# A change to a kernel

A Trainium2 kernel in Tile. Each change is traced through the code before it is run; then its result is given, and at the end why.

## The inputs

From the reference program:

~~~python
D_MODEL = 1024
BATCH = 1
SEQ = 512
DEPTH = 2
CHUNK = 64
N_MIXERS = 2
N_LAYERS_A = (DEPTH + 1) // 2
N_LAYERS_B = DEPTH // 2
A_HEADS = 8
A_HEAD_DIM = 64
A_V_DIM = 2 * A_HEAD_DIM
Q_BLOCK = 128
T5_BUCKETS = 32
T5_MAX_DIST = 1024
B_HEADS = 16
B_HEAD_DIM = D_MODEL // B_HEADS
LEFT_CHUNKS = 8
BAND = (LEFT_CHUNKS + 1) * CHUNK
MAX_REL = 256
N_EXPERTS = 16
N_GROUPS = 4
E_PER_GROUP = N_EXPERTS // N_GROUPS
TOPK_GROUPS = 1
TOP_K = 2
D_FF_EXPERT = 512
NORM_EPS = 1e-6
NEG_INF = -1e30
kernel_name = "hybrid_diffattn_chunkattn_grouped_moe"
_drawn_inputs = setup_inputs
def setup_inputs(seed: int = 0) -> dict:
    key = jax.random.key(seed)
    ks = jax.random.split(key, 24)
    D, F, E = D_MODEL, D_FF_EXPERT, N_EXPERTS
    nrm = lambda k, shape, s: jax.random.normal(k, shape, jnp.float32) * s
    gain = lambda k, shape: 1.0 + 0.02 * jax.random.normal(k, shape, jnp.float32)
    return {
        "x": nrm(ks[0], (BATCH, SEQ, D), 1.0),
        "c": nrm(ks[1], (BATCH, D), 1.0),
        "ada_w": nrm(ks[2], (DEPTH, D, 6 * D), 0.5 * D ** -0.5),
        "ada_b": nrm(ks[3], (DEPTH, 6 * D), 0.01),
        "norm_mix_g": gain(ks[4], (DEPTH, D)),
        "norm_ffn_g": gain(ks[5], (DEPTH, D)),
        "t5_bias": nrm(ks[6], (T5_BUCKETS, A_HEADS), 0.2),
        "a_w_qkv": nrm(ks[7], (N_LAYERS_A, D, 3 * D), D ** -0.5),
        "a_q_gain": gain(ks[8], (N_LAYERS_A, A_HEAD_DIM)),
        "a_k_gain": gain(ks[9], (N_LAYERS_A, A_HEAD_DIM)),
        "a_lambda": nrm(ks[10], (N_LAYERS_A, 4, A_HEAD_DIM), 0.1),
        "a_subln_g": gain(ks[11], (N_LAYERS_A, A_V_DIM)),
        "a_w_o": nrm(ks[12], (N_LAYERS_A, D, D), D ** -0.5),
        "b_w_qkv": nrm(ks[13], (N_LAYERS_B, D, 3 * D), D ** -0.5),
        "b_q_gain": gain(ks[14], (N_LAYERS_B, B_HEAD_DIM)),
        "b_k_gain": gain(ks[15], (N_LAYERS_B, B_HEAD_DIM)),
        "b_rel_bias": nrm(ks[16], (N_LAYERS_B, B_HEADS, 2 * MAX_REL + 1), 0.2),
        "b_w_o": nrm(ks[17], (N_LAYERS_B, D, D), D ** -0.5),
        "router_w": nrm(ks[18], (D, E), D ** -0.5),
        "router_bias": nrm(ks[19], (E,), 0.01),
        "moe_w_gate": nrm(ks[20], (DEPTH, E, D, F), D ** -0.5),
        "moe_w_up": nrm(ks[21], (DEPTH, E, D, F), D ** -0.5),
        "moe_w_down": nrm(ks[22], (DEPTH, E, F, D), F ** -0.5),
    }
def setup_inputs(seed=0):
    import zlib
    import numpy as np
    out = dict(_drawn_inputs(seed))
    spreads = {}
    factors = {'norm_mix_g': 4.612,
     'a_q_gain': 7.605,
     'a_k_gain': 5.93,
     'a_subln_g': 3.519,
     'b_q_gain': 8.0,
     'b_k_gain': 8.0,
     'b_rel_bias': 4.97}
    for name, (base, spread) in spreads.items():
        noise = np.random.default_rng([zlib.crc32(name.encode()), seed]).standard_normal(out[name].shape)
        drawn = base * np.exp(spread * noise) if base else spread * noise
        out[name] = __import__('jax').numpy.asarray(drawn.astype(out[name].dtype))
    for name, factor in factors.items():
        out[name] = (out[name] * factor).astype(out[name].dtype)
    return out
~~~

## The kernel

This version passes the check below. Parts that the changes do not touch are left out, as marked.

~~~python
import math
from contextlib import ExitStack
import numpy as np
import concourse.bass as bass
import concourse.tile as tile
from concourse import mybir
from concourse._compat import with_exitstack
F32 = mybir.dt.float32
F32R = mybir.dt.float32r
BF = mybir.dt.bfloat16
F16 = mybir.dt.float16
I32 = mybir.dt.int32
AF = mybir.ActivationFunctionType
OP = mybir.AluOpType
AX = mybir.AxisListType
PSUM = bass.MemoryType.PSUM
DRAM = bass.MemoryType.DRAM
D = 1024
S = 512
NT = S // 128
NE = 16
FF = 512
EPS = 1e-6
NEG = -1e30
RELW = 640
OOB = 1024.0
class Ring:
    def __init__(self, nc, pool, tag, bufs):
        self.nc, self.pool, self.tag, self.bufs = nc, pool, tag, bufs
        self.todo, self.ready, self.live = [], [], []
    def add(self, items):
        self.todo.extend(items)
        self.pump()
    def pump(self):
        while len(self.live) < self.bufs and self.todo:
            ap = self.todo.pop(0)
            t = self.pool.tile([128, 2048], F32, tag=self.tag, name=self.tag, bufs=self.bufs)
            self.nc.sync.dma_start(t.rearrange("p (a b) -> p a b", b=ap.shape[-1]), ap)
            self.ready.append(t)
            self.live.append([t, False])
    def take(self):
        return self.ready.pop(0)
    def done(self, t):
        for v in self.live:
            if v[0] is t:
                v[1] = True
        while self.live and self.live[0][1]:
            self.live.pop(0)
        self.pump()
def run_streams(streams):
    live = [[g, float(tot), 0.0] for g, tot in streams]
    while live:
        s = min(live, key=lambda v: v[2] / v[1])
        try:
            s[2] += next(s[0])
        except StopIteration:
            live.remove(s)
# ... lines 58 to 66 left out
):
    nc = tc.nc
    V, A, P, G = nc.vector, nc.scalar, nc.tensor, nc.gpsimd
    ctx.enter_context(tc.manual_schedule())
    const = ctx.enter_context(tc.tile_pool(name="const", bufs=1))
    small = ctx.enter_context(tc.tile_pool(name="small", bufs=3))
    dram = ctx.enter_context(tc.tile_pool(name="dram", bufs=1, space=DRAM))
    ringp = ctx.enter_context(tc.tile_pool(name="ring", bufs=1))
    psum = ctx.enter_context(tc.tile_pool(name="psum", bufs=1, space=PSUM))
    def bank(tag, bufs):
        return psum.tile([128, 512], F32, tag=tag, name=tag, bufs=bufs)
    def bc_row(ap, off, n):
        return bass.AP(tensor=ap.tensor, offset=ap.offset + off, ap=[[0, 128], [1, n]])
    def col(ap, off, p, n=1):
        return bass.AP(tensor=ap.tensor, offset=ap.offset + off, ap=[[n, p], [1, n]])
    def flip(b):
        v = b.rearrange("p (t i) -> p t i", i=128)
        return bass.AP(tensor=v.tensor, offset=v.offset + 127, ap=[list(v.ap[0]), list(v.ap[1]), [-1, 128]])
    bg = []
    def bg_step(n=1):
        for _ in range(n):
            if bg:
                bg.pop(0)()
    def rsqrt(n, src, scale, eps, later=False, out=None):
        m = small.tile([128, n], F32, tag="rq_m", name="rq_m")
        i = small.tile([128, n], I32, tag="rq_i", name="rq_i")
        y = small.tile([128, n], F32, tag="rq_y", name="rq_y") if out is None else out
        t = small.tile([128, n], F32, tag="rq_t", name="rq_t")
        ops = [
            lambda: V.tensor_scalar(m, src, scale, eps, op0=OP.mult, op1=OP.add),
            lambda: V.tensor_scalar(i, m.bitcast(I32), 1, None, op0=OP.logical_shift_right),
            lambda: V.tensor_scalar(y.bitcast(I32), i, -1, 0x5F3759DF, op0=OP.mult, op1=OP.add)]
        ops += 3 * [
            lambda: V.tensor_mul(t, y, m),
            lambda: V.scalar_tensor_tensor(t, t, -0.5, y, op0=OP.mult, op1=OP.mult),
            lambda: V.scalar_tensor_tensor(y, t, 1.5, y, op0=OP.add, op1=OP.mult)]
        if later:
            bg.extend(ops)
# ... lines 105 to 108 left out
    xs = const.tile([128, NT, D], F32)
    x_rows = x.rearrange("b (t p) d -> p (b t) d", p=128)
    for t in range(NT):
        nc.sync.dma_start(xs[:, t, :], x_rows[:, t, :])
    ccol = const.tile([128, 8], F32)
    G.dma_start(ccol, col(c, 0, 128, 8))
    R_A = 3
    ring = Ring(nc, ringp, "ring", R_A)
    def ada_item(l, g, j):
        return bass.AP(tensor=ada_w.tensor, offset=ada_w.offset + (l * D + j) * 6 * D + g * 2048,
                       ap=[[8 * 6 * D, 128], [2048, 1], [1, 2048]])
    def qkv_item(w, blk, q):
        return bass.AP(tensor=w.tensor, offset=w.offset + blk * D + q * 256,
                       ap=[[8 * 3 * D, 128], [3 * D, 8], [1, 256]])
    def wo_item(w, q):
        return bass.AP(tensor=w.tensor, offset=w.offset + q * 256 * D,
                       ap=[[D, 128], [128 * D, 2], [1, D]])
    BLOCKS = []
    for q in range(4):
        BLOCKS += [("qkv", 0, q), ("qkv", 1, q), ("qkv", 2, q)]
        if q == 2:
            BLOCKS.append(("wo", 0, 0))
    BLOCKS += [("wo", 0, 1), ("wo", 0, 2), ("wo", 0, 3)]
    ADA_SEQ = [(0, 1), (0, 2), (1, 0), (1, 1), (1, 2)]
    ada_list = [(l, g, j) for l, g in ADA_SEQ for j in range(8)]
    ada_after = [0, 4, 4] + [3] * 10 + [2, 0, 0]
    def w_item(l, b):
        kind, i, q = b
        if kind == "qkv":
            return qkv_item(a_w_qkv if l == 0 else b_w_qkv, i, q)
        return wo_item(a_w_o if l == 0 else b_w_o, q)
# ... lines 140 to 147 left out
    jp = const.tile([128, 128], I32)
    G.iota(jp, pattern=[[1, 128]], base=0, channel_multiplier=-1)
    ident = const.tile([128, 128], F32)
    V.tensor_scalar(ident, jp, 0.0, None, op0=OP.is_equal)
    before = const.tile([128, 128], F16)
    V.tensor_scalar(before, jp, 0.0, None, op0=OP.is_gt)
    ones_b = const.tile([128, 128], F16)
    V.memset(ones_b, 1.0)
    ones_f = const.tile([128, 1], F32)
    V.memset(ones_f, 1.0)
    slot1 = const.tile([128, 128], F16)
    G.iota(slot1, pattern=[[1, 128]], base=1, channel_multiplier=0,
           allow_small_or_imprecise_dtypes=True)
    lower = const.tile([128, 4, 4], F32)
    V.memset(lower, 0.0)
    for e in range(1, 4):
        V.memset(lower[:, e, 0:e], 1.0)
    tokid = const.tile([128, NT, NE], F32)
    G.iota(tokid, pattern=[[128, NT], [0, NE]], base=-int(OOB), channel_multiplier=1,
           allow_small_or_imprecise_dtypes=True)
    aux = const.tile([128, NT, NE, 2], F16)
    V.tensor_copy(aux[:, :, :, 0], tokid)
    rw = const.tile([128, 8, 32], F32)
    V.memset(rw, 0.0)
    rws = const.tile([128, 8, NE], F32)
    G.dma_start(rws, bass.AP(tensor=router_w.tensor, offset=router_w.offset,
                             ap=[[8 * NE, 128], [NE, 8], [1, NE]]))
    V.tensor_copy(rw[:, :, :NE], rws)
    rb = const.tile([128, NE], F32)
    G.dma_start(rb, bc_row(router_bias, 0, NE))
    gmix = const.tile([128, 2, 8], F32)
    gffn = const.tile([128, 2, 8], F32)
    for l in range(2):
        G.dma_start(gmix[:, l, :], col(norm_mix_g, l * D, 128, 8))
        G.dma_start(gffn[:, l, :], col(norm_ffn_g, l * D, 128, 8))
    qg = const.tile([128, 2, 2], F32)
    for l, (a, b) in enumerate(((a_q_gain, a_k_gain), (b_q_gain, b_k_gain))):
        for h in range(2):
            G.dma_start(qg[64 * h:64 * h + 64, l, 0:1], col(a, 0, 64))
            G.dma_start(qg[64 * h:64 * h + 64, l, 1:2], col(b, 0, 64))
    gain = const.tile([128, 2, 1], F32)
    V.scalar_tensor_tensor(gain, qg[:, :, 0:1], 0.125, qg[:, :, 1:2], op0=OP.mult, op1=OP.mult)
    lambda_init = 0.8 - 0.6 * math.exp(0.0)
    subg = const.tile([128, 128], F32)
    G.dma_start(subg, bc_row(a_subln_g, 0, 128))
    V.tensor_scalar(subg, subg, 1.0 - lambda_init, None, op0=OP.mult)
    lamb = const.tile([128, 4, 64], F32)
    G.dma_start(lamb, bc_row(a_lambda, 0, 256))
    lpr = const.tile([128, 2, 64], F32)
    lam2 = const.tile([128, 4], F32)
    V.tensor_mul(lpr[:, 0, :], lamb[:, 0, :], lamb[:, 1, :])
    V.tensor_mul(lpr[:, 1, :], lamb[:, 2, :], lamb[:, 3, :])
    V.tensor_reduce(lam2[:, 0:2], lpr, axis=AX.X, op=OP.add)
    A.activation(lam2[:, 2:4], lam2[:, 0:2], AF.Exp)
    nlam = const.tile([128, 1], F32)
    V.tensor_sub(nlam, lam2[:, 3:4], lam2[:, 2:3])
    V.tensor_scalar(nlam, nlam, -lambda_init, None, op0=OP.add)
    csil = const.tile([128, 8], F32)
    cth = const.tile([128, 8], F32)
    A.activation(cth, ccol, AF.Exp, scale=-1.0)
    V.tensor_scalar(cth, cth, 1.0, None, op0=OP.add)
    V.reciprocal(cth, cth)
    V.tensor_mul(csil, ccol, cth)
    modd = dram.tile([2, 6 * D], F32, name="modd")
    rowsA = dram.tile([8, RELW], F32, name="rowsA")
    rowsB = dram.tile([16, RELW], F32, name="rowsB")
    rset = tc.tile_pool(name="rset", bufs=1)
    with rset as rp:
        t5s = rp.tile([32, 8], F32)
        G.dma_start(t5s, t5_bias)
        oh = rp.tile([32, RELW], F32)
        G.dma_start(oh, t5_onehot)
        ra = rp.tile([8, RELW], F32)
        for o, n in ((0, 512), (512, 128)):
            b = bank("o", 1)
            P.matmul(b[0:8, :n], t5s, oh[:, o:o + n], start=True, stop=True)
            V.tensor_copy(ra[:, o:o + n], b[0:8, :n])
        G.dma_start(rowsA, ra)
        rbt = rp.tile([16, RELW], F32)
        G.dma_start(rbt[:, 256:RELW], bass.AP(tensor=b_rel_bias.tensor, offset=b_rel_bias.offset,
                                              ap=[[513, 16], [1, RELW - 256]]))
        V.tensor_copy(rbt[:, 0:256], rbt[:, 256:257].to_broadcast([16, 256]))
        G.dma_start(rowsB, rbt)
    wsp = ctx.enter_context(tc.tile_pool(name="wsp", bufs=4))
    def split_half(raw, k, scale=None, eng=V):
        s = slice(1024 * k, 1024 * k + 1024)
        hi = wsp.tile([128, 1024], F32R, tag="whi", name="whi")
        lo = wsp.tile([128, 1024], F32R, tag="wlo", name="wlo")
        if scale is not None:
            V.tensor_mul(raw[:, s], raw[:, s], scale)
        A.activation(hi, raw[:, s], AF.Copy)
        eng.tensor_sub(lo, raw[:, s], hi.bitcast(F32))
        return hi, lo
    mod_ps, adap = {}, []
    mcol = const.tile([128, 2, 4, 8], F32)
    pe_bg = []
    def cols(mr, outs):
        for k in range(2):
            cb = bank("tr", 2)
            for j in range(4):
                P.transpose(cb[0:64, 128 * j:128 * j + 128], mr[:, 4 * k + j:512:8], ident)
            for n, o, g in outs:
                for hf in range(2):
                    V.tensor_copy(o[64 * hf:64 * hf + 64, 4 * k:4 * k + 4], cb[0:64, 32 * (n + hf):512:128])
        for n, o, g in outs:
            if g is not None:
                V.scalar_tensor_tensor(o, o, 1.0, g, op0=OP.add, op1=OP.mult)
    def ada_chunk(l, g, j):
        t = ring.take()
        if j == 0:
            mod_ps[0] = bank("ada", 1)
            ab = adap[0].tile([128, 512], F32, tag="adab", name="adab", bufs=1)
            for n in range(4):
                G.dma_start(ab[32 * n:32 * n + 32, :],
                            bass.AP(tensor=ada_b.tensor,
                                    offset=ada_b.offset + l * 6 * D + g * 2048 + n * 512,
                                    ap=[[0, 32], [1, 512]]))
            mod_ps[1] = ab
        for n in range(4):
            P.matmul(mod_ps[0][32 * n:32 * n + 32, :], csil[:, j:j + 1].to_broadcast([128, 32]),
                     t[:, n * 512:n * 512 + 512], start=(j == 0), stop=(j == 7))
        ring.done(t)
        if j < 7:
            return
        mr = adap[0].tile([128, 512], F32, tag="modrow", name="modrow", bufs=1)
        V.tensor_add(mr, mod_ps[0], mod_ps[1])
        for n in ((), (0, 1), (2, 3))[g]:
            o = g * 2048 + n * 512
            G.dma_start(modd[l:l + 1, o:o + 512], mr[32 * n:32 * n + 1, :])
        outs = ([(0, mcol[:, l, 0, :], None), (2, mcol[:, l, 1, :], gmix[:, l, :])],
                [(2, mcol[:, l, 2, :], None)], [(0, mcol[:, l, 3, :], gffn[:, l, :])])[g]
        pe_bg.append(lambda: cols(mr, outs))
    ssq = const.tile([128, NT, 2], F32)
    def square(t, nb, sq):
        A.activation(sq, xs[:, t, 512 * nb:512 * nb + 512], AF.Square, accum_out=ssq[:, t, nb:nb + 1])
    def first_parts():
        raw = ring.take()
        parts = [split_half(raw, k, eng=G) for k in range(2)]
        ring.done(raw)
        return parts
    def mixer(l, on_x, before_tail, tail_side, first):
        st = ExitStack()
        att = st.enter_context(tc.tile_pool(name="att", bufs=1))
        adap.append(att)
        hst = ExitStack()
        htp = hst.enter_context(tc.tile_pool(name="htp", bufs=1, side="right"))
        hT_hi = htp.tile([128, 8, S], F32R, name="hT_hi")
        hT_lo = htp.tile([128, 8, S], F32R, name="hT_lo")
        xn = [htp.tile([128, D], F32, tag="big", name="big", bufs=4) for _ in range(NT)]
# ... lines 297 to 300 left out
        ss = small.tile([128, NT], F32, tag="ssq", name="ss")
        V.tensor_add(ss, ssq[:, :, 0], ssq[:, :, 1])
        rs = rsqrt(NT, ss, 1.0 / D, EPS)
        for t, b in enumerate(xn):
            if t % 2:
                A.activation(b, xs[:, t, :], AF.Copy, scale=rs[:, t:t + 1])
            else:
                V.tensor_scalar(b, xs[:, t, :], rs[:, t:t + 1], None, op0=OP.mult)
        if l == 0:
            for j in range(8):
                ada_chunk(0, 0, j)
            while pe_bg:
                pe_bg.pop(0)()
        state = {}
        def load_split(i):
            raw = ring.take()
            parts = []
            def piece(k):
                parts.append(split_half(raw, k, state["g1"] if BLOCKS[i][0] == "wo" else None))
                if k == 1:
                    ring.done(raw)
            return parts, piece
        cur = first or first_parts()
        state["cur"] = load_split(1)
        acc = [bank("mm", 2), bank("mm", 2), bank("s", 2), bank("s", 2)]
        raw0 = att.tile([128, NT, 256], F32, tag="g1", name="raw0", bufs=1)
        def acc_j(j):
            wh, wl = cur[j // 4]
            w = slice(256 * (j % 4), 256 * (j % 4) + 256)
            for t in range(NT):
                for i, (a, b) in enumerate(((hT_hi, wh), (hT_lo, wh), (hT_hi, wl))):
                    P.matmul(acc[t][:, :256], a[:, j, 128 * t:128 * t + 128], b[:, w],
                             start=(j == 0 and i == 0), stop=(j == 7 and i == 2))
        for j in range(8):
# ... lines 335 to 338 left out
            f = att.tile([128, 512], F32, tag="hf", name="hf", bufs=2)
            A.activation(hT_hi[:, j, :], b, AF.Identity, scale=sj, bias=bj)
            if j % 2:
                A.activation(f, b, AF.Identity, scale=sj, bias=bj)
            else:
                V.tensor_scalar(f, b, sj, bj, op0=OP.mult, op1=OP.add)
            V.tensor_sub(hT_lo[:, j, :], f, hT_hi[:, j, :].bitcast(F32))
            if j:
# ... lines 347 to 350 left out
        for t in range(NT):
            A.activation(raw0[:, t, :], acc[t][:, :256], AF.Copy)
        qkvT = {}
        Tt = {}
        oT = {}
        def load_T(p):
            if p > 7:
                return
            n = 1 if l == 0 else 2
            rows = rowsA if l == 0 else rowsB
            for i in range(n):
                t = att.tile([128, 512], F32, tag="T", name="T", bufs=4)
                G.dma_start(t, bass.AP(tensor=rows.tensor, offset=rows.offset + (n * p + i) * RELW + 1,
                                       ap=[[1, 128], [1, 512]]))
                G.memset(t[64:128, 448:512], NEG)
                Tt[p, i] = t
        def post_qk(i, q, raw):
            sq = htp.tile([128, NT, 256], F32, tag="big", name="big", bufs=4)
            A.activation(sq, raw, AF.Square)
            ss = small.tile([128, 16], F32, tag="ss", name="ss")
            bg.extend([lambda: None] * 4)
            bg.append(lambda: V.tensor_reduce(ss, sq.rearrange("p t (h d) -> p (t h) d", d=64),
                                              axis=AX.X, op=OP.add))
            r = rsqrt(16, ss, 1.0 / 64, EPS, later=True)
            v3 = raw.rearrange("p t (h d) -> p (t h) d", d=64)
            bg.append(lambda: V.tensor_mul(v3, v3, r[:, :, None].to_broadcast([128, 16, 64])))
            state["post"] = (i, q, raw)
        def main_block(n):
            kind, i, q = BLOCKS[n]
            parts, _ = state["cur"]
            nxt = load_split(n + 1) if n + 1 < len(BLOCKS) else None
            adas = []
            if l == 0:
                adas = [ada_list.pop(0) for _ in range(ada_after[n])]
# ... lines 385 to 390 left out
            def tick():
                nonlocal n_y
                n_y += 1
                bg_step(2)
                if pe_bg and n_y in (3, 5):
                    pe_bg.pop(0)()
                if side and n_y >= slots_[-len(side)] and n_y in slots_:
                    side.pop(0)()
            if kind == "qkv":
                raw = (att if i == 2 else htp).tile([128, NT, 256], F32, tag="v" if i == 2 else "big", name="raw",
# ... lines 401 to 447 left out
        def flush_post():
# ... lines 449 to 452 left out
            t_ = att.tile([128, 2, S], F32, tag="qT" if i == 0 else "kT", name="qkT", bufs=2)
# ... lines 454 to 463 left out
        def main_stream(ns):
            for n in ns:
                for k, cst in enumerate(main_block(n)):
                    yield cst
                    if k == (9 if BLOCKS[n][0] == "qkv" else 5):
                        flush_post()
        def att_stream(q):
            qT, kT, v = qkvT[q, 0], qkvT[q, 1], qkvT[q, 2]
            ohi = att.tile([128, 2, S], F32R, tag="ohi", name="ohi", bufs=2)
            olo = att.tile([128, 2, S], F32R, tag="olo", name="olo", bufs=2)
            oT[q] = (ohi, olo)
            ob = {}
            def scores(pr, qt):
                nk = 128 * (qt + 1)
                st_ = small.tile([128, 6], F32, tag="st", name="st")
# ... lines 479 to 485 left out
                for m in range(2):
                    T = Tt[2 * q + pr, 0 if l == 0 else m]
                    p = att.tile([128, 512], F32, tag="p", name="p", bufs=4)
# ... lines 489 to 496 left out
            def weigh(pr, qt, pl, st_):
# ... lines 498 to 501 left out
                if l == 0:
                    V.tensor_mul(st_[:, 5:6], st_[:, 5:6], nlam)
                    bg_step(1)
                    V.tensor_scalar(p1[:, :nk], p1[:, :nk], st_[:, 5:6], None, op0=OP.mult)
                    bg_step(1)
                    V.scalar_tensor_tensor(p0[:, :nk], p0[:, :nk], st_[:, 4:5], p1[:, :nk],
                                           op0=OP.mult, op1=OP.add)
                    return [p0]
                V.tensor_scalar(p0[:, :nk], p0[:, :nk], st_[:, 4:5], None, op0=OP.mult)
                V.tensor_scalar(p1[:, :nk], p1[:, :nk], st_[:, 5:6], None, op0=OP.mult)
                return pl
            def turn(pr, qt, pl):
                nk = 128 * (qt + 1)
                r = []
                for m, p in enumerate(pl):
                    b = bank("tr", 2)
                    for kt in range(qt + 1):
                        s = slice(128 * kt, 128 * kt + 128)
                        P.transpose(b[:, s], p[:, s], ident)
                    pT = att.tile([128, 512], F32, tag="pT", name="pT", bufs=3)
                    if m == 0:
                        A.activation(pT[:, :nk], b[:, :nk], AF.Copy)
                    else:
                        V.tensor_copy(pT[:, :nk], b[:, :nk])
                    r.append(pT)
                return r
            def values(pr, qt, pT):
                w = 128 // len(pT)
                if qt == 0:
                    ob[pr] = bank("o", 1)
                for m, p in enumerate(pT):
                    o = ob[pr][:, 128 * qt + w * m:128 * qt + w * m + w]
                    for kt in range(qt + 1):
                        P.matmul(o, p[:, 128 * kt:128 * kt + 128],
                                 v[:, kt, 128 * pr + w * m:128 * pr + w * m + w],
                                 start=(kt == 0), stop=(kt == qt))
            def finish_a(pr):
                on = att.tile([128, 4, 128], F32, tag="on", name="on", bufs=2)
                A.activation(on, ob[pr], AF.Copy)
                if l == 0:
                    s4 = small.tile([128, 4], F32, tag="s4", name="s4")
                    osq = att.tile([128, 4, 128], F32, tag="hf", name="hf", bufs=2)
# ... lines 544 to 551 left out
            def finish_b(ohi, olo, pr, on):
                bg_step(len(bg))
                b = bank("tr", 2)
                for t in range(NT):
                    P.transpose(b[:, 128 * t:128 * t + 128], on[:, t, :], ident)
                oh_ = ohi[:, pr, :].rearrange("p (t i) -> p t i", i=128)
                A.activation(oh_, flip(b), AF.Copy)
                V.tensor_sub(olo[:, pr, :].rearrange("p (t i) -> p t i", i=128), flip(b), oh_.bitcast(F32))
# ... lines 560 to 583 left out
        def att_cost():
            return 25.5
        idx = {b: n for n, b in enumerate(BLOCKS)}
        groups = []
        for q in range(4):
            groups.append([idx["qkv", i, q] for i in range(3)] + ([idx["wo", 0, 0]] if q == 2 else []))
        groups.append([idx["wo", 0, 1], idx["wo", 0, 2]])
        load_T(0)
        groups[0] = groups[0][1:]
        post_qk(0, 0, raw0)
        for n, ns in enumerate(groups):
            streams = [(main_stream(ns), 4 * 2600.0 * len(ns) * (1.25 if n == 4 else 1.0))]
            if 1 <= n <= 4:
                streams.append((att_stream(n - 1), att_cost()))
            if n == 1:
                state["g1"] = att.tile([128, D], F32, tag="g1", name="g1", bufs=1)
# ... lines 600 to 602 left out
            if n == 4:
                state["finish_b"](*state.pop("fin"))
            if n == 3:
                hst.close()
                before_tail()
        return st, main_stream([idx["wo", 0, 3]])
    def weights_items(l):
        def gu(w, e, h):
            return bass.AP(tensor=w.tensor, offset=w.offset + (l * NE + e) * D * FF + h * 4 * FF,
                           ap=[[8 * FF, 128], [FF, 4], [1, FF]])
        def dn(e, h):
            return bass.AP(tensor=moe_w_down.tensor,
                           offset=moe_w_down.offset + (l * NE + e) * D * FF + h * 2 * D,
                           ap=[[4 * D, 128], [D, 2], [1, D]])
        it = []
        for e in range(NE + 1):
# ... lines 619 to 627 left out
    R_M, R_N = 4, 5
    first = None
    for l in range(2):
        tp, mst = ExitStack(), ExitStack()
        hs = dram.tile([S, D], F32, name=f"hs{l}")
        yb = dram.tile([2 * S, D], F32, name=f"yb{l}")
        lgps = {}
        srw = small.tile([128, NE], F32, tag="srw", name="srw", bufs=2)
        rstd = small.tile([128, NT], F32, tag="rstd", name="rstd", bufs=2)
        T = {}
        def before_tail():
            T["ring"] = Ring(nc, mst.enter_context(tc.tile_pool(name="mring", bufs=1, side="right")), "mring", R_M)
            T["p"] = tp.enter_context(tc.tile_pool(name="trans", bufs=1, side="right"))
            T["ss"] = small.tile([128, NT], F32, tag="ssx", name="ssx")
            ring.add([a for _, a, w in items if w == 0])
            T["ring"].add([a for _, a, w in items if w == 1])
            if l == 0:
                ring.add([w_item(1, b) for b in BLOCKS])
# ... lines 646 to 648 left out
        def ring_of(w):
            return (ring, T["ring"], T.get("ring2"))[w]
# ... lines 651 to 664 left out
        def on_x(t):
            p = T["p"]
            bg_step(len(bg))
            if t == 0:
                T["rwa"] = p.tile([128, 8, 32], F32, name="rwa")
# ... lines 670 to 676 left out
            hT = p.tile([128, 8, 128], F32, tag="hTr", name="hTr", bufs=1)
            h = p.tile([128, D], F32, tag="h", name="h", bufs=2)
# ... lines 679 to 688 left out
            def rows():
                A.activation(h, xs[:, t, :], AF.Copy, scale=rstd[:, t:t + 1])
                nc.sync.dma_start(hs[128 * t:128 * t + 128, :], h)
# ... lines 692 to 695 left out
            T["lsb"] = p.tile([128, 128], F32, name="lsb")
# ... lines 697 to 705 left out
        mp = mst.enter_context(tc.tile_pool(name="moe", bufs=1))
# ... lines 707 to 709 left out
        sc = rt.tile(E4, F32, name="sc")
# ... lines 711 to 713 left out
        A.activation(sc, sc, AF.Exp, scale=-1.0)
        V.tensor_scalar(sc, sc, 1.0, None, op0=OP.add)
        V.reciprocal(sc, sc)
        sel = rt.tile(E4, F32, name="sel")
        V.tensor_tensor(sel, sc, rb[:, None, :].to_broadcast(E4), op=OP.add)
        s4 = sel.rearrange("p t (g e) -> p (t g) e", e=4)
        def beats(src, n):
            sh = [128, n, 4, 4]
            gt = rt.tile(sh, F16, name=f"gt{n}")
            eq = rt.tile(sh, F16, name=f"eq{n}")
            i0, i1 = src[:, :, None, :].to_broadcast(sh), src[:, :, :, None].to_broadcast(sh)
            rk = rt.tile([128, n, 4], F32, name=f"rk{n}")
            return rk, [
                lambda: V.tensor_tensor(gt, i0, i1, op=OP.is_gt),
                lambda: V.tensor_tensor(eq, i0, i1, op=OP.is_equal),
                lambda: V.tensor_tensor(eq, eq, lower[:, None, :, :].to_broadcast(sh), op=OP.mult),
                lambda: V.tensor_add(gt, gt, eq),
                lambda: V.tensor_reduce(rk, gt, axis=AX.X, op=OP.add)]
        pr6 = rt.tile([128, 16, 6], F32, name="pr6")
        gs = rt.tile([128, NT, 4], F32, name="gs")
# ... lines 734 to 749 left out
        top = rt.tile([128, 16, 4], F32, name="top")
        V.tensor_scalar(top, rk, 2.0, None, op0=OP.is_lt)
        rg_b = rkg.rearrange("p t g -> p (t g)")[:, :, None].to_broadcast([128, 16, 4])
        Mb = rt.tile(E4, F16, name="Mb")
# ... lines 754 to 760 left out
        posm = rt.tile(E4, F32, name="posm")
        ohk = {}
        def choice(k):
            r01 = rt.tile([128, 16, 4], F32, name=f"r{k}")
            ohk[k] = rt.tile(E4, F32, name=f"oh{k}")
            V.tensor_scalar(r01, rk, float(k), None, op0=OP.is_equal)
            V.scalar_tensor_tensor(ohk[k].rearrange("p t (g e) -> p (t g) e", e=4), rg_b, 0.0, r01,
                                   op0=OP.is_equal, op1=OP.mult)
# ... lines 769 to 772 left out
        idx = rt.tile([128, NE, 2], I32, name="idx")
        oneh = {}
        def slot_rows(e):
            o = oneh[e] = mp.tile([128, NT, 128], F16, tag="oneh", name="oneh", bufs=2)
            for t in range(NT):
                V.tensor_scalar(o[:, t, :], slot1, posm[:, t, e:e + 1], None, op0=OP.is_equal)
        def slot_index(e):
            b = bank("tr", 2)
            o = oneh.pop(e)
            for t in range(NT):
                P.matmul(b[:, 0:2], o[:, t, :], aux[:, t, e, :], start=(t == 0), stop=(t == NT - 1))
            V.tensor_scalar(idx[:, e, :], b[:, 0:2], OOB, None, op0=OP.add)
        HG = 3
        hgs = [mp.tile([128, D], F32, tag="hg", name="hg", bufs=HG) for i in range(HG)]
        for t in hgs:
            G.memset(t, 0.0)
        def gather(e):
            G.indirect_dma_start(out=hgs[e % HG], out_offset=None, in_=hs,
                                 in_offset=bass.IndirectOffsetOnAxis(ap=idx[:, e, 0:1], axis=0),
                                 bounds_check=S - 1, oob_is_err=False)
        scats = []
        def scatter(e, y):
            s = G.indirect_dma_start(out=yb, out_offset=bass.IndirectOffsetOnAxis(ap=idx[:, e, 1:2], axis=0),
                                     in_=y, in_offset=None, bounds_check=2 * S - 1, oob_is_err=False)
            for o in scats:
                tc.declare_no_dep(s.ins, o.ins, reason="each row is written by one expert")
            scats.append(s)
# ... lines 800 to 808 left out
        cmax = rt.tile([128, 1], F32, name="cmax")
        V.tensor_reduce(cmax, b2[:, 0:NE], axis=AX.X, op=OP.max)
        flag = rt.tile([1, 1], I32, name="flag")
        V.tensor_copy(flag, cmax[0:1, :])
        g2 = mp.tile([128, D], F32, name="g2")
        G.dma_start(g2, bc_row(modd, l * 6 * D + 5 * D, D))
        w12 = rt.tile([128, 3, NT], F32, name="w12")
        wt = rt.tile(E4, F32, name="wt")
        PAIR = (NE - 2, NE - 1)
        wsl = rt.tile([128, 2], F32, name="wsl")
        spread = {}
        def gate_weights():
            choice(0)
            for k in range(2):
                V.tensor_mul(wt, sc, ohk[k])
                V.tensor_reduce(w12[:, k, :], wt, axis=AX.X, op=OP.add)
            V.tensor_add(w12[:, 2, :], w12[:, 0, :], w12[:, 1, :])
            V.reciprocal(w12[:, 2, :], w12[:, 2, :])
            for k in range(2):
                V.tensor_mul(w12[:, k, :], w12[:, k, :], w12[:, 2, :])
        def pair_rows(e):
            o = mp.tile([128, NT, 128], F32, tag="oneh32", name="oneh32")
            for t in range(NT):
                V.tensor_scalar(o[:, t, :], slot1, posm[:, t, e:e + 1], None, op0=OP.is_equal)
            w = rt.tile([128, 2, NT], F32, tag="wpair", name="wpair")
            for k in range(2):
                V.tensor_mul(w[:, k, :], ohk[k][:, :, e], w12[:, k, :])
            V.tensor_add(w[:, 0, :], w[:, 0, :], w[:, 1, :])
            oneh[e] = o, w
        def pair_weight(e):
            o, w = oneh[e]
            b = bank("tr", 2)
            for t in range(NT):
                P.matmul(b[:, 0:1], o[:, t, :], w[:, 0, t:t + 1], start=(t == 0), stop=(t == NT - 1))
            i = e - PAIR[0]
            V.tensor_copy(wsl[:, i:i + 1], b[:, 0:1])
        def pair_cols(e):
            o, _ = oneh.pop(e)
            b = bank("tr", 2)
            for t in range(NT):
                P.transpose(b[:, 128 * t:128 * t + 128], o[:, t, :], ident)
            spread[e] = mp.tile([128, NT, 128], F32R, name=f"spread{e - PAIR[0]}")
            A.activation(spread[e], b, AF.Copy)
        hgT, gps, ups, he, heT = {}, {}, {}, {}, {}
        def turned(src, k, n):
            b = bank("tr", 2)
            for j in range(4):
                P.transpose(b[:, 128 * j:128 * j + 128], src[:, 4 * k + j:n * 128:n], ident)
            return b
        def t_rows(src, k, f):
            b = turned(src, k, 8)
            for j in range(4):
                A.activation(f[:, j, :], b[:, 128 * j:128 * j + 128], AF.Identity,
                             scale=mcol[:, l, 3, 4 * k + j:4 * k + j + 1],
                             bias=mcol[:, l, 2, 4 * k + j:4 * k + j + 1])
        def t_parts(src):
            hi = mp.tile([128, 8, 128], F32R, tag="hgTh", name="hgTh")
            lo = mp.tile([128, 8, 128], F32R, tag="hgTl", name="hgTl")
            for k in range(2):
                s = slice(4 * k, 4 * k + 4)
                f = mp.tile([128, 4, 128], F32, tag="hgTf", name="hgTf")
                t_rows(src, k, f)
                A.activation(hi[:, s, :], f, AF.Copy)
                V.tensor_sub(lo[:, s, :], f, hi[:, s, :].bitcast(F32))
            return hi, lo
        def t_mid(src, pool):
            d = pool.tile([128, 4, 128], F32, tag="heT", name="heT")
            A.activation(d, turned(src, 0, 4), AF.Copy)
            return d
        def three(o, lh, ll, wh, wl, first, last):
            for i, (a, b) in enumerate(((lh, wh), (ll, wh), (lh, wl))):
                P.matmul(o, a, b, start=(first and i == 0), stop=(last and i == 2))
        def half(lhs, tag):
            b = bank(tag, 2)
            for k in range(4):
                wh, wl = split_q.pop(0)
                for j in range(2):
                    w = slice(512 * j, 512 * j + 512)
                    three(b, lhs[0][:, 2 * k + j, :], lhs[1][:, 2 * k + j, :], wh[:, w], wl[:, w],
                          k == 0 and j == 0, k == 3 and j == 1)
                split_next()
            return b
        def act1(g, pool):
            t = pool.tile([128, FF], F32, tag="th", name="th", bufs=2 if pool is mp else 1)
            A.activation(t, g, AF.Tanh, scale=0.5)
            V.scalar_tensor_tensor(t, t, 1.0, g, op0=OP.add, op1=OP.mult)
            return t
        def act2(t, u, pool):
            V.scalar_tensor_tensor(t, t, 0.5, u, op0=OP.mult, op1=OP.mult)
            return t
        def evac_y(banks, pool):
            y = pool.tile([128, D], F32, tag="y", name="y", bufs=2 if pool is mp else 1)
            for nb in range(2):
                s = slice(512 * nb, 512 * nb + 512)
                V.tensor_mul(y[:, s], banks[nb], g2[:, s])
            return y
        def overflow():
            cv = nc.values_load(flag[0:1, 0:1], min_val=0, max_val=S)
            with tc.If(cv > 128):
                with tc.tile_pool(name="ovf", bufs=1, side="right") as op_:
                    pe4 = op_.tile([128, NT], F32, name="pe4")
                    ax4 = op_.tile([128, NT, 2], F16, name="ax4")
                    ps4 = op_.tile([128, NT], F32, name="ps4")
                    oho = op_.tile([128, NT, 128], F16, name="oho")
                    hgo = op_.tile([128, D], F32, name="hgo")
                    ixo = op_.tile([128, 2], I32, name="ixo")
                    G.memset(hgo, 0.0)
                    with tc.For_i(0, NE, 1) as ev:
# ... lines 917 to 920 left out
                        def chunk(i, h):
                            n = 2 if i == 2 else 4
                            w = op_.tile([128, 2048], F32, tag="wo", name="wo", bufs=2)
                            w = w.rearrange("p (a b) -> p a b", a=n)
                            nc.sync.dma_start(w, wsrc[i][:, n * h:n * h + n, :])
                            return w
                        for s in range(1, NT):
# ... lines 928 to 937 left out
                            hTo = op_.tile([128, 8, 128], F32, tag="hTo", name="hTo")
# ... lines 939 to 958 left out
        def add_rows():
            cp = cst.enter_context(tc.tile_pool(name="comb", bufs=1, side="right"))
            for t in range(NT):
                for k in range(2):
                    y = cp.tile([128, D], F32, name=f"yc{t}{k}")
                    nc.sync.dma_start(y, yb[k * S + 128 * t:k * S + 128 * t + 128, :])
                    bg.append(lambda t=t, k=k, y=y: add(t, k, y))
        def add(t, k, y):
            if k == 0:
                V.scalar_tensor_tensor(xs[:, t, :], y, w12[:, k, t:t + 1], xs[:, t, :], op0=OP.mult, op1=OP.add)
            else:
                A.activation(y, y, AF.Copy, scale=w12[:, k, t:t + 1])
                G.tensor_add(xs[:, t, :], xs[:, t, :], y)
        TILES = [(t, nb) for nb in range(2) for t in range(NT)]
        ysplit, cb = {}, {}
        def split_y(e, banks):
            i = e - PAIR[0]
            y = mp.tile([128, D], F32, tag="y", name="y", bufs=2)
            hi = wsp.tile([128, D], F32R, tag="whi", name="whi")
            lo = wsp.tile([128, D], F32R, tag="wlo", name="wlo")
# ... lines 979 to 986 left out
        def combine(e, tiles):
            for c in tiles:
                t, nb = c
                if e == PAIR[0]:
                    n = TILES.index(c) // 2
                    cb[c] = bank(("mm", "s", "tr", "o" if c == TILES[6] else "ada")[n], 2 if n < 3 else 1)
                for k in range(2):
                    P.matmul(cb[c], spread[e][:, t, :], ysplit[e][k][:, 512 * nb:512 * nb + 512],
                             start=(e == PAIR[0] and k == 0), stop=(e == PAIR[1] and k == 1))
        def next_slots(e):
# ... lines 997 to 1002 left out
            if e == 2:
                z = mp.tile([128, D], F32, tag="y", name="z", bufs=2)
# ... lines 1005 to 1012 left out
        T["ring2"] = Ring(nc, rst.enter_context(tc.tile_pool(name="mring2", bufs=1, side="right")), "mring2", R_N)
        T["ring2"].add([a for _, a, w in items if w == 2])
        hgT[0] = t_parts(hgs[0])
        for e in range(NE + 1):
# ... lines 1017 to 1027 left out
            if e:
                f = t_mid(he.pop(e - 1), mp)
                heT[e - 1] = [f]
                if e - 1 not in PAIR:
                    hi = mp.tile([128, 2, 128], F32R, tag="heTh", name="heTh")
                    lo = mp.tile([128, 2, 128], F32R, tag="heTl", name="heTl")
# ... lines 1034 to 1075 left out
        for c in TILES:
# ... lines 1077 to 1080 left out
            if l == 0:
                square(t, nb, mp.tile([128, 512], F32, tag="th", name="sq", bufs=2))
# ... lines 1083 to 1086 left out
def _t5_onehot():
    rel = np.arange(RELW) - S
    nb, mx = 16, 8
    n = np.abs(rel)
    nf = np.maximum(n, 1).astype(np.float32)
    large = mx + (np.log(nf / np.float32(mx)) / np.float32(math.log(1024 / mx)) * np.float32(nb - mx)).astype(np.int32)
    b = np.where(rel > 0, nb, 0) + np.where(n < mx, n, np.minimum(large, nb - 1))
    return (np.arange(32)[:, None] == b[None, :]).astype(np.float32)
_INS = ["x", "c", "ada_w", "ada_b", "norm_mix_g", "norm_ffn_g", "t5_bias",
# ... lines 1096 to 1098 left out
_OUTS = [((1, S, D), "float32")]
def kernel(**inputs):
# ... lines 1101 to 1107 left out
    for name in _INS + ["t5_onehot"]:
        a = np.ascontiguousarray(ins[name])
        arrays[f"in_{name}_dram"] = a
        args.append(nc.dram_tensor(f"in_{name}_dram", a.shape, mybir.dt.from_np(a.dtype),
                                   kind="ExternalInput").ap())
    for i, (shape, dtype) in enumerate(_OUTS):
        args.append(nc.dram_tensor(f"out_{i}_dram", shape, mybir.dt.from_np(np.dtype(dtype)),
# ... lines 1115 to 1120 left out
~~~

## The check

Each version is built for the chip and then run in the instruction-level simulator with its race detector on. The run must end, and the outputs must be finite and agree with the reference within bounds. A version can fail by a data race, a semaphore race, a deadlock, NaN or inf, wrong values, a read of memory that it has not written, or a refusal by the build. The simulator fills memory that was never written with NaN and refuses most reads of bytes that still belong to an earlier tile. Tile gives a tile its slot at its first write; tiles of one tag take their slots in the order in which the code first writes them, while other ready work may be reordered; a deadlock over slots is found when the kernel is built.

## Change 1, to the kernel above

~~~diff
--- before.py
+++ after.py
@@ -108,10 +108,16 @@
         return y
     xs = const.tile([128, NT, D], F32)
     x_rows = x.rearrange("b (t p) d -> p (b t) d", p=128)
+    ccol = const.tile([128, 8], F32)
+    nc.sync.dma_start(ccol, col(c, 0, 128, 8))
     for t in range(NT):
         nc.sync.dma_start(xs[:, t, :], x_rows[:, t, :])
-    ccol = const.tile([128, 8], F32)
-    G.dma_start(ccol, col(c, 0, 128, 8))
+    csil = const.tile([128, 8], F32)
+    cth = const.tile([128, 8], F32)
+    A.activation(cth, ccol, AF.Exp, scale=-1.0)
+    V.tensor_scalar(cth, cth, 1.0, None, op0=OP.add)
+    V.reciprocal(cth, cth)
+    V.tensor_mul(csil, ccol, cth)
     R_A = 3
     ring = Ring(nc, ringp, "ring", R_A)
     def ada_item(l, g, j):
@@ -167,9 +173,11 @@
            allow_small_or_imprecise_dtypes=True)
     aux = const.tile([128, NT, NE, 2], F16)
     V.tensor_copy(aux[:, :, :, 0], tokid)
+    rset = ExitStack()
+    rp = rset.enter_context(tc.tile_pool(name="rset", bufs=1))
     rw = const.tile([128, 8, 32], F32)
     V.memset(rw, 0.0)
-    rws = const.tile([128, 8, NE], F32)
+    rws = rp.tile([128, 8, NE], F32)
     G.dma_start(rws, bass.AP(tensor=router_w.tensor, offset=router_w.offset,
                              ap=[[8 * NE, 128], [NE, 8], [1, NE]]))
     V.tensor_copy(rw[:, :, :NE], rws)
@@ -191,9 +199,9 @@
     subg = const.tile([128, 128], F32)
     G.dma_start(subg, bc_row(a_subln_g, 0, 128))
     V.tensor_scalar(subg, subg, 1.0 - lambda_init, None, op0=OP.mult)
-    lamb = const.tile([128, 4, 64], F32)
+    lamb = rp.tile([128, 4, 64], F32)
     G.dma_start(lamb, bc_row(a_lambda, 0, 256))
-    lpr = const.tile([128, 2, 64], F32)
+    lpr = rp.tile([128, 2, 64], F32)
     lam2 = const.tile([128, 4], F32)
     V.tensor_mul(lpr[:, 0, :], lamb[:, 0, :], lamb[:, 1, :])
     V.tensor_mul(lpr[:, 1, :], lamb[:, 2, :], lamb[:, 3, :])
@@ -202,17 +210,10 @@
     nlam = const.tile([128, 1], F32)
     V.tensor_sub(nlam, lam2[:, 3:4], lam2[:, 2:3])
     V.tensor_scalar(nlam, nlam, -lambda_init, None, op0=OP.add)
-    csil = const.tile([128, 8], F32)
-    cth = const.tile([128, 8], F32)
-    A.activation(cth, ccol, AF.Exp, scale=-1.0)
-    V.tensor_scalar(cth, cth, 1.0, None, op0=OP.add)
-    V.reciprocal(cth, cth)
-    V.tensor_mul(csil, ccol, cth)
     modd = dram.tile([2, 6 * D], F32, name="modd")
     rowsA = dram.tile([8, RELW], F32, name="rowsA")
     rowsB = dram.tile([16, RELW], F32, name="rowsB")
-    rset = tc.tile_pool(name="rset", bufs=1)
-    with rset as rp:
+    with rset:
         t5s = rp.tile([32, 8], F32)
         G.dma_start(t5s, t5_bias)
         oh = rp.tile([32, RELW], F32)
@@ -252,31 +253,59 @@
         for n, o, g in outs:
             if g is not None:
                 V.scalar_tensor_tensor(o, o, 1.0, g, op0=OP.add, op1=OP.mult)
-    def ada_chunk(l, g, j):
-        t = ring.take()
-        if j == 0:
-            mod_ps[0] = bank("ada", 1)
-            ab = adap[0].tile([128, 512], F32, tag="adab", name="adab", bufs=1)
-            for n in range(4):
-                G.dma_start(ab[32 * n:32 * n + 32, :],
-                            bass.AP(tensor=ada_b.tensor,
-                                    offset=ada_b.offset + l * 6 * D + g * 2048 + n * 512,
-                                    ap=[[0, 32], [1, 512]]))
-            mod_ps[1] = ab
+    def ada_bias(l, g):
+        ab = adap[0].tile([128, 512], F32, tag="adab", name="adab", bufs=1)
         for n in range(4):
-            P.matmul(mod_ps[0][32 * n:32 * n + 32, :], csil[:, j:j + 1].to_broadcast([128, 32]),
-                     t[:, n * 512:n * 512 + 512], start=(j == 0), stop=(j == 7))
-        ring.done(t)
-        if j < 7:
-            return
+            G.dma_start(ab[32 * n:32 * n + 32, :],
+                        bass.AP(tensor=ada_b.tensor, offset=ada_b.offset + l * 6 * D + g * 2048 + n * 512,
+                                ap=[[0, 32], [1, 512]]))
+        return ab
+    def ada_rows(l, g, ps, ab):
         mr = adap[0].tile([128, 512], F32, tag="modrow", name="modrow", bufs=1)
-        V.tensor_add(mr, mod_ps[0], mod_ps[1])
+        V.tensor_add(mr, ps, ab)
         for n in ((), (0, 1), (2, 3))[g]:
             o = g * 2048 + n * 512
             G.dma_start(modd[l:l + 1, o:o + 512], mr[32 * n:32 * n + 1, :])
         outs = ([(0, mcol[:, l, 0, :], None), (2, mcol[:, l, 1, :], gmix[:, l, :])],
                 [(2, mcol[:, l, 2, :], None)], [(0, mcol[:, l, 3, :], gffn[:, l, :])])[g]
         pe_bg.append(lambda: cols(mr, outs))
+    def ada_first():
+        ps, ab = bank("ada", 1), ada_bias(0, 0)
+        for j in range(8):
+            t = ring.take()
+            for n in range(4):
+                P.matmul(ps[32 * n:32 * n + 32, :], csil[:, j:j + 1].to_broadcast([128, 32]),
+                         t[:, n * 512:n * 512 + 512], start=(j == 0), stop=(j == 7))
+            ring.done(t)
+        ada_rows(0, 0, ps, ab)
+    def ada_chunk(l, g, j):
+        t = ring.take()
+        if j == 0:
+            while mod_ps.get("open"):
+                pe_bg.pop(0)()
+            mod_ps["open"] = True
+            mod_ps[0] = adap[0].tile([128, 2048], F32, tag="adas", name="adas", bufs=1)
+        acc, cj = mod_ps[0], csil[:, j:j + 1]
+        v, g_ = slice(0, 1024), slice(1024, 2048)
+        if j == 0:
+            V.tensor_scalar(acc[:, v], t[:, v], cj, None, op0=OP.mult)
+            G.tensor_scalar(acc[:, g_], t[:, g_], cj, None, op0=OP.mult)
+        else:
+            V.scalar_tensor_tensor(acc[:, v], t[:, v], cj, acc[:, v], op0=OP.mult, op1=OP.add)
+            G.tensor_scalar(t[:, g_], t[:, g_], cj, None, op0=OP.mult)
+            G.tensor_add(acc[:, g_], acc[:, g_], t[:, g_])
+        ring.done(t)
+        if j < 7:
+            return
+        ab = ada_bias(l, g)
+        def total():
+            ps = bank("ada", 1)
+            for n in range(4):
+                P.matmul(ps[32 * n:32 * n + 32, :], ones_f.to_broadcast([128, 32]),
+                         acc[:, 512 * n:512 * n + 512], start=True, stop=True)
+            mod_ps["open"] = False
+            ada_rows(l, g, ps, ab)
+        pe_bg.append(total)
     ssq = const.tile([128, NT, 2], F32)
     def square(t, nb, sq):
         A.activation(sq, xs[:, t, 512 * nb:512 * nb + 512], AF.Square, accum_out=ssq[:, t, nb:nb + 1])
@@ -307,10 +336,8 @@
             else:
                 V.tensor_scalar(b, xs[:, t, :], rs[:, t:t + 1], None, op0=OP.mult)
         if l == 0:
-            for j in range(8):
-                ada_chunk(0, 0, j)
-            while pe_bg:
-                pe_bg.pop(0)()
+            ada_first()
+            pe_bg.pop(0)()
         state = {}
         def load_split(i):
             raw = ring.take()
@@ -359,7 +386,7 @@
             n = 1 if l == 0 else 2
             rows = rowsA if l == 0 else rowsB
             for i in range(n):
-                t = att.tile([128, 512], F32, tag="T", name="T", bufs=4)
+                t = att.tile([128, 512], F32, tag="T", name="T", bufs=2 + 2 * l)
                 G.dma_start(t, bass.AP(tensor=rows.tensor, offset=rows.offset + (n * p + i) * RELW + 1,
                                        ap=[[1, 128], [1, 512]]))
                 G.memset(t[64:128, 448:512], NEG)
@@ -518,7 +545,7 @@
                     for kt in range(qt + 1):
                         s = slice(128 * kt, 128 * kt + 128)
                         P.transpose(b[:, s], p[:, s], ident)
-                    pT = att.tile([128, 512], F32, tag="pT", name="pT", bufs=3)
+                    pT = att.tile([128, 512], F32, tag="pT", name="pT", bufs=2 + l)
                     if m == 0:
                         A.activation(pT[:, :nk], b[:, :nk], AF.Copy)
                     else:
~~~

### Trace

1. The hunks in order.
 - `ccol` is loaded on `nc.sync` before `xs`, and `csil`/`cth` are computed there.
 - `rset` becomes an ExitStack opened earlier. `rws`, `lamb` and `lpr` move into it from `const`.
 - The old `csil` block goes, and `with rset:` now closes the stack.
 - `ada_chunk` is split into `ada_bias`, `ada_rows`, `ada_first` (PE accumulation) and a V/G accumulation into a new `[128, 2048]` F32 tile, tag `adas`. `total` is deferred through `pe_bg`.
 - The l == 0 prologue calls `ada_first()` and one `pe_bg.pop(0)()`.
 - `T` gets `2 + 2 * l` slots and `pT` gets `2 + l`.

2. `ccol` and `csil`. Is every byte written before it is read? `nc.sync.dma_start(ccol, col(c, 0, 128, 8))` fills 128 x 8 with c[8p + j]. The Exp, the +1, the reciprocal and the product then run on that tile in that order. The first reader is the matmul in `ada_first`, far later. `ada_item` reads row 8p + j of `ada_w`, so column j of `csil` still matches chunk j.

3. The `rset` pool. `rws` is read by `V.tensor_copy(rw[:, :, :NE], rws)`. `lamb` is read by the two multiplies and `lpr` by the reduce, all before `with rset:` exits. No printed line names any of the three afterwards. `wsp` is opened after the exit, so the nesting of pools is kept. Its tiles may reuse those bytes, and Tile orders that reuse by dependencies. `const` tiles made while `rset` is open are nothing new in kind: `mcol` and `ssq` are made after `wsp` opens.

4. Space. Layer 0 gains `adas`, 2048 * 4 = 8192 bytes per partition. `T` goes from 4 to 2 slots of 2048, giving back 4096. `pT` goes from 3 to 2, giving 2048. `rws` is 8*16*4 = 512, `lamb` 1024, `lpr` 512, giving 2048. The sum is 8192 - 4096 - 2048 - 2048 = 0. In layer 1 `adas` is never requested, because `adas = [...]` is filled only for l == 0, so that layer shrinks by 2048. While `rset` lives, its larger contents are matched by the smaller `const`, with no `att` or `wsp` open yet.

5. `ada_first`. One bank of tag `ada` has four outputs on partitions 32n..32n+31, each with `start=(j == 0)`. Do the four starts clear each other? The Trainium skill's PSUM page says that a start clears the written bits of the bank only on the quadrants written, so the four groups are independent. At j = 7 they stop, and `V.tensor_add(mr, ps, ab)` reads one PSUM operand and one SBUF operand. `pe_bg` then holds exactly one `cols`, so the single pop empties it and `mcol[:, 0, 0:2]` is written before use.

6. Accumulation, first trip (0,1), j = 0: V writes columns 0..1023 of `acc` and G writes 1024..2047. Together they cover the whole tile. For j = 1..7 V does `t * cj + acc`. G scales its half of `t` in place, then adds. V's half of `t` is untouched by G. Can the ring reload overwrite `t` early? `ring.done(t)` follows the three operations that touch it, and the next DMA into that slot waits for them through Tile. G's second instruction reads what its first wrote, on the same partitions, and Tile tracks that dependency as well. All G operands (`t`, `csil`, `acc`) are in SBUF, so the ban on PSUM for that engine does not arise.

7. `total`. `ones_f` is `[128, 1]` F32, set by `V.memset(ones_f, 1.0)` before any chunk. Broadcast to 32 columns it has the shape that `csil[:, j:j+1]` had. Each matmul is N = 512 F32, one bank, start and stop both True, one quadrant each. The value is the sum over p of the sum over j of csil[p,j] * w[8p+j, n]: the same 1024 products, all in fp32. Only the order of summation differs.

8. Can the loop `while mod_ps.get("open")` pop an empty list, or a new tile take a slot too soon? `open` becomes True at j = 0. At the next j = 0 the previous j = 7 has appended `total`, which clears the flag, so the loop ends. `ada_after` by block gives cumulative 0, 4, 8, 11, 14, 17, 20, 23, 26, 29, 32, 35, 38, 40, 40, 40.
 - Block 5 handles chunks 14, 15, 16. Chunk 15 ends (0,2) and chunk 16 starts (1,0). If no tick has intervened, the loop emits `total` there, leaving its `cols` queued.
 - Block 8 does the same with chunks 23 and 24.
 - Elsewhere the end falls on a block's last chunk.
 The old `acc` is therefore read before the single `adas` slot gets its next first write.

9. `modrow` and `adab`, one slot each. After `ada_first`, a new `mr` is written only inside `total`. The older `cols` stands ahead of `total` in the first-in first-out list, so its transposes are emitted first. `ab` is loaded at j = 7, and the previous group's `tensor_add` was emitted before this group's j = 0. No slot wait points at a later instruction.

10. `cols` may now be emitted from inside `ada_chunk`, and it takes `tr` banks twice. Is another `tr` tile half used then? The printed users `turn` and `finish_b` write and read theirs within one call with no yield, and `finish_b` drains `bg` before taking its bank. The place in `main_block` where a chunk is called is left out, as is part of `flush_post`.

11. End of layer 0. Chunk 39 is in block 13, so `total` and then `cols` must leave the list before `att` closes. `tick` pops at counts 3 and 5 of each block, and blocks 14 and 15 add no chunk. Even a list untouched in block 13 empties in block 14, if a wo block ticks five times. `flush_post` at k == 5 shows at least six yields there; the tick calls themselves are unseen. `mcol[:, 1, 3]` is needed only in layer 1.

12. `T` with two slots. Layer 0 loads one tile per p, layer 1 two per p with four slots. Both hold two values of p. The `load_T` calls are left out apart from `load_T(0)`; none printed gives layer 0 more lookahead.

13. `pT` with two slots. Layer 0's `weigh` returns `[p0]`, so `turn` makes one tile. Layer 1 makes two with three slots. If a second `turn` preceded the first `values`, layer 1 would have four tiles open on three slots, so a lookahead by one is unlikely there; layer 0 even has room for it.

14. Weighing. No printed line leads to a fault. The riskiest new access is the single-slot `adas` tile whose reader is deferred; `while mod_ps.get("open")` before the new tile closes it. What remains is the unseen tick count near the end of layer 0 and the exact zero of the space sum. The forecast is a pass.

Verdict before the run: it passes the check (chance of passing: 86 in 100).

### Result

The version produced NaN or inf.

~~~text
NonfiniteError: modd_152 has 131072 nan elements, 100%
~~~

## Trying a fix

The message says that a read of the DRAM tile `modd` found 131072 elements, all NaN. That is 128 * 1024, the size of a `bc_row` read of one D-wide gate into all partitions. The earliest such read is likely the load of `state["g1"]`, in the left-out lines after its tile at n == 1, from `modd[0, 2D:3D]`. That gate is group (0,1), chunks 0 to 7, which blocks 1 and 2 take, four each. Before the change, j == 7 emitted the `modd` writes at once. Now `pe_bg.append(total)` defers them through `ada_rows` to a tick, likely one of block 3, after the load. The load thus reads unwritten memory. The repair must emit the write first. Emptying `pe_bg` before the `g1` tile does so and keeps the other totals deferred; the `g2` loads come many blocks after their groups.

~~~diff
--- before.py
+++ after.py
@@ -624,4 +624,6 @@
                 streams.append((att_stream(n - 1), att_cost()))
             if n == 1:
+                while pe_bg:
+                    pe_bg.pop(0)()
                 state["g1"] = att.tile([128, D], F32, tag="g1", name="g1", bufs=1)
                 G.dma_start(state["g1"], bc_row(modd, l * 6 * D + 2 * D, D))
~~~

At n == 1 of layer 0 the loop emits `total`, its two `modd` writes and the `cols` behind it, so the gate load follows its writers. No stream runs between groups, so no `tr` or `ada` bank should be half used, and no tile is added. In layer 1 the list should be empty. The unseen ticks remain as a risk that the first fault may have hidden. Chance of passing: 85 in 100.

The patched version passed the check.

The run confirms that emptying `pe_bg` before the `g1` tile removes the NaN; the patched version was not run on a chip. The load of `g1` is left out of the kernel above, but the patch prints it as a context line, with the offset `l * 6 * D + 2 * D`. That the entry would otherwise be popped in block 3 is still inferred, since the tick calls and the place where a chunk is called are left out. The patch cures the fault: the writes of `modd` now come before that load. It gives up the deferral of the first `total` and its `cols` past group 0; later groups keep theirs. No printed line shows another place to mend.

## Why change 1 failed

Tile takes dependencies in the order in which the code emits the accesses, so a load emitted before the write of its bytes gets no wait on that write. In the kernel before the change, `ada_chunk` emitted the `modd` writes itself at j = 7, inside group 0, and so ahead of everything under `if n == 1:`. A chip would be harmed too: `g1` would hold leftover DRAM bytes, which scale the wo weights (not run).

The trace in hindsight. Steps 7 to 11 followed `total` and its deferral, but only for its value, its own tiles and banks, and `mcol`. Step 11 asked when the list empties and answered that "`mcol[:, 1, 3]` is needed only in layer 1". It never listed who reads `modd`, the other output of `ada_rows`. No step asked what fills the `g1` tile made under `if n == 1:`; its load is left out of the kernel above and appears only in the patch, but the tile and `bc_row` are printed there.

Step 8's own totals (8 chunks after block 2), together with `groups[0] = groups[0][1:]`, put j = 7 in the last block of group 0, with the `g1` tile directly behind it. The printed `n_y in (3, 5)` allows a late append to stay queued past its block. Step 14's choice of the `adas` tile as the riskiest new access is therefore false: the deferred write of `modd` was riskier, and `modd` is the tile that the message names. The chunk totals stand, and since the patched version adds no tile and passes, the space sum of step 4 hid no second fault.

To carry over. When a change moves a producer into a deferred queue, list every reader of everything it writes, DRAM rows included, and compare where each reader is emitted with the latest point at which the queue entry can be popped.
